# A change to a kernel

A Trainium2 kernel in raw Bass. Each change is traced through the code before it is run; then its result is given, and at the end why.

## The inputs

From the reference program:

~~~python
D_MODEL = 1024
BATCH = 1
SEQ = 256
DEPTH = 2
N_A_LAYERS = DEPTH // 2
N_B_LAYERS = DEPTH - N_A_LAYERS
D_FF = 2816
A_HEADS = 8
A_KEY_DIM = 128
A_VAL_DIM = D_MODEL // A_HEADS
A_FORGET_DIM = A_HEADS * A_KEY_DIM
A_VAL_WIDTH = A_HEADS * A_VAL_DIM
A_IN_WIDTH = 2 * A_FORGET_DIM + 2 * A_VAL_WIDTH
A_CHUNK = 64
B_WINDOWS = (128, 512, 2048)
B_DILATIONS = (1, 4, 16)
B_GROUPS = 3
B_HEADS = 16
B_HEAD_DIM = D_MODEL // B_HEADS
B_QKV_WIDTH = B_GROUPS * B_HEADS * B_HEAD_DIM
B_BLOCK = 128
NUM_BUCKETS = 32
MAX_DISTANCE = 2048
EPS = 1e-6
N_A_LAYERS_2 = DEPTH // 2
N_B_LAYERS_2 = DEPTH - N_A_LAYERS_2
HEAD_DIM = 64
SB_HEADS = D_MODEL // HEAD_DIM
SWA_Q_HEADS = D_MODEL // HEAD_DIM
SWA_KV_HEADS = 4
SWA_GROUP = SWA_Q_HEADS // SWA_KV_HEADS
WINDOW = 128
Q_BLOCK = 128
ROPE_THETA = 10000.0
RMS_EPS = 1e-6
FFN_RES_SCALE = 0.5
_drawn_inputs = setup_inputs
def setup_inputs(seed=0):
    out = dict(first_inputs(seed))
    for name, value in second_inputs(seed + 1).items():
        if name != "x":
            out[name + "_2"] = value
    return out
def setup_inputs(seed=0):
    import zlib
    import numpy as np
    out = dict(_drawn_inputs(seed))
    spreads = {}
    factors = {'k_gain': 3.381,
     'b_q_gain': 3.607,
     'ffn1_norm_2': 6.31,
     'mix_norm_2': 4.928,
     'ffn2_norm_2': 7.312,
     'kv_norm_2': 8.0,
     'swa_sinks_2': 166.074,
     'final_norm_2': 23.987}
    for name, (base, spread) in spreads.items():
        noise = np.random.default_rng([zlib.crc32(name.encode()), seed]).standard_normal(out[name].shape)
        drawn = base * np.exp(spread * noise) if base else spread * noise
        out[name] = __import__('jax').numpy.asarray(drawn.astype(out[name].dtype))
    for name, factor in factors.items():
        out[name] = (out[name] * factor).astype(out[name].dtype)
    return out
~~~

## The kernel

This version passes the check below. Parts that the changes do not touch are left out, as marked.

~~~python
import math
from contextlib import ExitStack
import numpy as np
import concourse.bass as bass
from concourse import mybir
ALU = mybir.AluOpType
ACT = mybir.ActivationFunctionType
AX = mybir.AxisListType
F32 = mybir.dt.float32
F32R = mybir.dt.float32r
I32 = mybir.dt.int32
P = 128
T = 256
D = 1024
KC = D // P
FF = 2816
FC = FF // P
FPAIRS = FC // 2
W2 = 2 * P
NPAIR = KC // 2
# ... lines 21 to 27 left out
GROUPS = 3
# ... lines 29 to 33 left out
SWAPPED = 1
A_HEADS = 8
LEVELS = 8
HALF_BLOCK = P // 2
# ... lines 38 to 40 left out
HALVES = {
    "k8": ((0, 4 * W2, 4), (4 * W2, 4 * W2, 4)),
    "k11": ((0, 6 * W2, 6), (6 * W2, 5 * W2, 5)),
}
SLOT = FC // 2 * W2
HALF = 6 * W2
# ... lines 47 to 54 left out
CONST_AT = {}
# ... lines 56 to 60 left out
def constants():
    c = np.zeros((P, CONST_COLS), np.float32)
    def put(name, value):
        at, width = CONST_AT[name]
        c[:value.shape[0], at:at + width] = value.reshape(value.shape[0], width)
# ... lines 66 to 78 left out
    for half in range(2):
# ... lines 80 to 89 left out
    half = HD // 2
# ... lines 91 to 103 left out
def build_program(nc, io, upto=None):
# ... lines 105 to 107 left out
    def sem(name):
        return ctx.enter_context(nc.semaphore(name))
# ... lines 110 to 113 left out
    fills = [NPAIR]
# ... lines 115 to 119 left out
    for layer in layers:
        if layer.startswith("ffn"):
            stage(f"up{layer[3:]}", "k8", 2 * FPAIRS)
            stage(f"down{layer[3:]}", "k11", 2 * NPAIR, 2)
        if layer == "hgrn":
            stage("hgrn", "k8", 4 * A_HEADS // 2)
        if layer == "dil":
            stage("dil", "k8", 3 * GROUPS * HEADS // 4)
        if layer == "stick":
            stage("stick", "k8", 3 * HEADS // 4)
        if layer == "swa_kv":
            stage("swa_kv", "k8", 2)
        if layer == "swa":
            stage("swa", "k8", HEADS // 4)
        if layer in ("hgrn", "dil", "stick", "swa"):
            stage(f"{layer}_out", "k8", NPAIR)
# ... lines 136 to 160 left out
    update_of = {name: e for e, (name, _) in enumerate(updates)}
    LAST = len(updates) - 1
    g_before, k_before = [], []
    for e in range(LAST + 1):
        g_before.append(KC * sum(u[0] == "g" for _, us in updates[:e] for u in us))
        k_before.append(KC * sum(u[0] == "k" for _, us in updates[:e] for u in us))
# ... lines 167 to 169 left out
    raw = sb("raw", [P, 4, HALF])
# ... lines 171 to 194 left out
    CONSTS = CONST_AT["hg_mask"][0]
    cst = sb("cst", [P, CONSTS])
# ... lines 197 to 199 left out
    q_gain = sb("q_gain", [P, GROUPS])
    lb = sb("lb", [P, A_HEADS])
    oml = sb("oml", [P, A_HEADS])
    ln_oml = sb("ln_oml", [P, A_HEADS])
    lbt = sb("lbt", [P, 4, A_HEADS])
    eps = sb("eps", [P, 1])
    sinks = sb("sinks", [P, HEADS])
    r = sb("r", [P, 2, T])
    ms = sb("ms", [P, T])
    ms_ln = sb("ms_ln", [P, T])
    r0 = sb("r0", [P, T])
    r_col = sb("r_col", [P, P])
    r_diag = sb("r_diag", [P, P])
    newton = sb("newton", [P, 2, T])
    sq = sb("sq", [P, 2 * T])
    acc = sb("acc", [P, 2 * T])
    sq_two = sb("sq_two", [P, 2 * T])
    sq_last = newton.rearrange("p c t -> p (c t)")
    squares_of = (acc, sq, sq_two, sq_last)
    def const(name):
        at, width = CONST_AT[name]
        return cst[:, at:at + width]
    flat = lambda t: t.rearrange("p c t -> p (c t)")
    ident, ones = const("ident"), const("ones")
    region = ExitStack()
    hT = sb("hT", [P, FC, 2, T], F32R, region)
    gate = sb("gate", [P, 2 * T], F32, region)
    gate_e = sb("gate_e", [P, 2 * T], F32, region)
    gate_s = sb("gate_s", [P, 2 * T], F32, region)
    gate_r = sb("gate_r", [P, 2 * T], F32, region)
    h = sb("h", [P, 2 * T], F32, region)
    kv_t = sb("kv_t", [P, 2 * T], F32, region)
    kv_c = sb("kv_c", [P, 2 * T], F32, region)
    kv_s = sb("kv_s", [P, 2 * T], F32, region)
    kdup = sb("kdup", [P, KV_HEADS, T], F32, region)
    v2 = sb("v2", [P, 2, KV_HEADS * HD], F32, region)
    rope = sb("rope", [P, 2, T], F32, region)
    swa_mask = sb("swa_mask", [P, T], F32, region)
    region.close()
    init = ExitStack()
    x_in = sb("x_in", [P, T // P, D], F32, init)
    rows_in = sb("rows_in", [P, P], F32, init)
    out_sb = sb("out_sb", [P, T // P, D], F32, init)
    init.close()
    bias_dram = nc.dram_tensor("bias_by_distance", (GROUPS * HEADS * P * ROW,), F32, kind="Internal").ap()
    ps = ctx.enter_context(nc.psum_tensor("ps", [P, 8, 2 * T], F32))
    UP_BANKS, DOWN_BANKS = (3, 0), (3, 5)
    X_BANKS = (0, 1, 5, 6)
    OUT_TURNED = (0, 1, 2, 7)
    BANK_LAST = 3
    BANK_SUM = 2
    OUT_BANKS = {"hgrn_out": (0, 1, 6, 7), "dil_out": (0, 1, 2, 6), "stick_out": (0, 1, 2, 5), "swa_out": (0, 1, 2, 6)}
    def out_before(name):
        return (NPAIR - 1) * [n for n in OUT_BANKS if n in stages].index(name)
    w_arrived = [sem(f"w_arrived{q}") for q in range(4)]
    hi_done = sem("hi_done")
    lo_done = sem("lo_done")
    slot_done = sem("slot_done")
    first_half_done = sem("first_half_done")
    evac_done = sem("evac_done")
# ... lines 260 to 266 stand in the diff
    aux_ready = sem("aux_ready")
    lb_steps = sem("lb_steps")
    lb_exp = sem("lb_exp")
    lb_ready = sem("lb_ready")
    eps_ready = sem("eps_ready")
    bias_in, bias_masked, bias_made, bias_copied, bias_stored = [sem(n) for n in ("bias_in", "bias_masked", "bias_made", "bias_copied", "bias_stored")]
    xhi_done = sem("xhi_done")
    xg_ready = sem("xg_ready")
    xk_ready = sem("xk_ready")
    sq_done = sem("sq_done")
    acc_done = sem("acc_done")
    ss_ready = sem("ss_ready")
    ms_ready = sem("ms_ready")
    ms_ln_done = sem("ms_ln_done")
    r0_ready = sem("r0_ready")
    newton_a = sem("newton_a")
    newton_b = sem("newton_b")
    r_ready = sem("r_ready")
    r_col_ready = sem("r_col_ready")
    gate_copied = sem("gate_copied")
    h_copied, h_made = sem("h_copied"), sem("h_made")
    gate_made = sem("gate_made")
    half_added = sem("half_added")
    gate_exp = sem("gate_exp")
    gate_den = sem("gate_den")
    gate_ln = sem("gate_ln")
    sig_ready = sem("sig_ready")
    gr_done = sem("gr_done")
    gs_done = sem("gs_done")
    hhi_done = sem("hhi_done")
    hT_ready = sem("hT_ready")
    out_ready = sem("out_ready")
    o_ready = sem("o_ready")
    final_y = sem("final_y")
    final_turned = sem("final_turned")
    final_copied = [sem(f"final_copied{t}") for t in range(T // P)]
    out_stored = sem("out_stored")
    def at(st, i, j):
        return st["base"] + j + 2 * i, st["base"] // 2 + i, j
    def ahead_of(st, i, j):
        n, n2, par = at(st, i, j)
        if isinstance(i, int):
            return n + 2, n2 + 1, par, kinds[n + 2] if n + 2 < len(kinds) else None
        return n + 2, n2 + 1, par, st["kind"]
    def first_to_last(eng, count, body):
        body(0)
        with eng.Fori(1, count - 1) as i:
            body(i)
        body(count - 1)
    def bank_of(fill):
        return ps[:, fill % 2, :]
    def pair(ap):
        return ap.rearrange("p (c t) -> p c t", c=2)
    def r_of(e):
        return r[:, e % 2:e % 2 + 1, :].broadcast_to([P, 2, T])
    def hidden(i, part):
        return hT[:, bass.ds(2 * i, 2), part, :]
    def wide(bank, part):
        return ps[:, bank:bank + 2, T * part:T * (part + 1)]
    x_flat = flat(x[:, :, :])
    xpair = lambda m: x_flat[:, 2 * T * m:2 * T * (m + 1)]
    operand = {"g": (xg_hi, xg_lo), "k": (xk_hi, xk_lo)}
    ffn_weights = [(io["ffn_w_in"][layer, k], io["ffn_w_out"][layer, k]) for layer in range(2) for k in range(2)]
    ffn_weights += [(io[f"ffn{k}_w_in_2"][layer], io[f"ffn{k}_w_out_2"][layer]) for layer in range(2) for k in (1, 2)]
    order = [name for name in stages if name in reads]
    before = dict(zip(order[1:], order))
# ... lines 333 to 368 left out
    HG_TICKS = HG_SLOTS + NPAIR
# ... lines 370 to 397 left out
    def hg_cols(hd):
        return slice(T * (hd % 2), T * (hd % 2 + 1))
# ... lines 400 to 427 left out
        sem(n) for n in ("dl_scored", "dl_biased", "dl_neg", "dl_exp", "dl_rd", "dl_sc0", "dl_sc1")]
# ... lines 429 to 432 left out
    DL_TICKS = DL_SLOTS + NPAIR
# ... lines 434 to 449 left out
    def dl_qk_number(t):
        u, j, _ = dl_slot(t)
# ... lines 452 to 461 left out
    def dl_rows(a, g):
        odd = (a + (g == SWAPPED)) % 2
        return slice(HD * odd, HD * (odd + 1))
# ... lines 465 to 476 left out
    sk_hi = sb("sk_hi", [P, 6 * T], F32R, region)
    sk_lo = sb("sk_lo", [P, 6 * T], F32R, region)
    region.close()
    sk_const = sem("sk_const")
    sk_hid, sk_lod = sem("sk_hid"), sem("sk_lod")
    sk_z, sk_abs, sk_ex, sk_ln, sk_spd, sk_sum, sk_wr = [sem(n) for n in ("sk_z", "sk_abs", "sk_ex", "sk_ln", "sk_spd", "sk_sum", "sk_wr")]
    sk_pv, sk_ohi = [sem(n) for n in ("sk_pv", "sk_ohi")]
    SK_UNITS = HEADS // 4
    SK_QK = 2 * SK_UNITS
    SK_SLOTS = SK_QK + SK_UNITS
    SK_TICKS = SK_SLOTS + NPAIR
    SK_BANK, SK_OUT = 2, 6
    sk_all = ps[:, SK_BANK:SK_BANK + 4, :].rearrange("p b n -> p (b n)")[:, T:7 * T]
    def sk_first(ap, odd):
        return ap[:, T + 2 * T * odd:3 * T + 2 * T * odd].rearrange("p (a t) -> p a t", a=2)
    def sk_second(ap, odd):
        return ap[:, 5 * T * odd:5 * T * odd + T].rearrange("p (a t) -> p a t", a=2)
    def sk_scores_at(t):
        return [u for u in range(SK_UNITS) if t == 2 * u + 2]
    def sk_sums_at(t):
        return [u for u in range(SK_UNITS) if t == 2 * u + 4]
    def sk_values_at(t):
        return [u for u in range(SK_UNITS) if t == SK_QK + u + 1]
    kv_rope_in = sem("kv_rope_in")
    kv_rot, kv_cos, kv_sin, kv_sum, kv_dup, kv_dupd = [
        sem(n) for n in ("kv_rot", "kv_cos", "kv_sin", "kv_sum", "kv_dup", "kv_dupd")]
    KV_ROT, KV_DUP = 6, 5
    def rope_of(which):
        return rope[:, which:which + 1, :].broadcast_to([P, 2, T])
    region = ExitStack()
    sw_t = sb("sw_t", [P, 2, 2 * T], F32, region)
    sw_c = sb("sw_c", [P, 2, 2 * T], F32, region)
    sw_q = sb("sw_q", [P, 2, 2 * T], F32, region)
    sw_s = sb("sw_s", [P, 2 * T], F32, region)
    sw_S = sb("sw_S", [P, 2, 6 * T], F32, region)
    sw_PT = sb("sw_PT", [P, 6 * T], F32, region)
    sw_max, sw_nmax, sw_sum, sw_sink, sw_den, sw_rcp = [
        sb(n, [P, 2, 2, 4], F32, region) for n in ("sw_max", "sw_nmax", "sw_sum", "sw_sink", "sw_den", "sw_rcp")]
    sw_oT = [sb(f"sw_oT{n}", [P, KC, T], F32R, region) for n in range(2)]
    region.close()
    sw_rot, sw_cos, sw_sin, sw_qr, sw_scored, sw_masked, sw_neg, sw_dm, sw_exp, sw_snk = [
        sem(n) for n in ("sw_rot", "sw_cos", "sw_sin", "sw_qr", "sw_scored", "sw_masked", "sw_neg", "sw_dm", "sw_exp", "sw_snk")]
    sw_dn, sw_rd, sw_sc0, sw_sc1, sw_turned, sw_PTd, sw_pv, sw_ohi, sw_even = [
        sem(n) for n in ("sw_dn", "sw_rd", "sw_sc0", "sw_sc1", "sw_turned", "sw_PTd", "sw_pv", "sw_ohi", "sw_even")]
    SW_UNITS = HEADS // 4
    SW_TICKS = SW_UNITS + NPAIR
    SW_BANK, SW_OUT = 3, 7
    def sw_scores(a, tile):
        c, odd = divmod(a, 2)
        return ps[:, SW_BANK + odd, T * c:T * (c + 1)] if tile else ps[:, SW_BANK + 2, P * a:P * (a + 1)]
    def sw_biased(u, a, tile):
        S = sw_S[:, u % 2, :]
        return S[:, T * a:T * (a + 1)] if tile else S[:, 4 * T + P * a:4 * T + P * (a + 1)]
    sw_turn = ps[:, SW_BANK:SW_BANK + 3, :].rearrange("p b n -> p (b n)")
    def sw_keys0(ap, a):
        return ap[:, T * a:T * (a + 1)]
    def sw_keys1(ap, a):
        return ap[:, 4 * T + P * a:4 * T + P * (a + 1)]
    def sw_at(t, offset):
        return [u for u in range(SW_UNITS) if u + offset == t]
# ... lines 537 to 543 stand in the diff
                sp.wait_ge(lo_done, 2 * n + half + 1)
                sp.dma_start(raw[:, 2 * par + half, :size].rearrange("p (k w) -> p k w", w=W2),
                             source(k, k + chunks)).then_inc(w_arrived[2 * par + half], 16)
                k += chunks
        def columns(w):
            v = w.rearrange("(k p) n -> p k n", p=P)
            return lambda col, k0=0: lambda a, b: v[:, k0 + a:k0 + b, bass.ds(col, W2)]
# ... lines 551 to 557 stand in the diff
            with sp.Fori(0, NPAIR) as i:
                load(*at(st, i, 0), "k11", w_out(i * W2))
                load(*at(st, i, 1), "k11", w_out(i * W2, FC // 2))
        def twos(name, col, skip=0, count=None):
            st = {**stages[name], "base": stages[name]["base"] + 2 * skip}
            w, first = col
            take = columns(w)
            with sp.Fori(0, (count or st["count"]) // 2) as i:
                for j in range(2):
                    load(*at(st, i, j), "k8", take(2 * W2 * i + (first + W2 * j)))
        def rows_of(name, w):
            st = stages[name]
            with sp.Fori(0, NPAIR // 2) as i:
                for j in range(2):
                    n, _, par = at(st, i, j)
                    for half in range(2):
                        sp.wait_ge(lo_done, 2 * n + half + 1)
                        sp.dma_start(raw[:, 2 * par + half, :D], w[bass.ds(4 * P * i + P * (2 * j + half), P), :]).then_inc(w_arrived[2 * par + half], 16)
        def two_units(name, sources):
            st = stages[name]
            per = len(sources)
            with sp.Fori(0, HEADS // 8) as v:
                for j, (w, first) in enumerate(2 * sources):
                    load(*at(st, per * v + j // 2, j % 2), "k8", columns(w)(2 * W2 * v + (first + W2 * (j // per))))
        def units(name, sources):
            st = stages[name]
            per = len(sources)
            with sp.Fori(0, HEADS // 4) as u:
                for j, (w, first) in enumerate(sources):
                    load(*at(st, per // 2 * u + j // 2, j % 2), "k8", columns(w)(W2 * u + first))
        for layer in layers:
            if layer.startswith("ffn"):
                ffn(int(layer[3:]))
            if layer == "hgrn":
                two_units("hgrn", [(io["a_w_in"][0], D * part) for part in range(3)])
                twos("hgrn", (io["a_w_in"][0], 3 * D), 3 * A_HEADS // 4, D // W2)
                rows_of("hgrn_out", io["a_w_out"][0])
            if layer == "dil":
                two_units("dil", [(w, D * g) for g in range(GROUPS) for w in (io["b_w_q"][0], io["w_kv"])]
                          + [(io["w_kv"], QKV + D * g) for g in range(GROUPS)])
                rows_of("dil_out", io["b_w_o"][0])
            if layer == "stick":
                units("stick", [(io["sb_w_qkv_2"][0], 0), (io["sb_w_qkv_2"][0], D)])
                twos("stick", (io["sb_w_qkv_2"][0], 2 * D), HEADS // 4, D // W2)
                rows_of("stick_out", io["sb_w_o_2"][0])
            if layer == "swa_kv":
                twos("swa_kv", (io["kv_w_2"], 0))
            if layer == "swa":
                twos("swa", (io["swa_w_q_2"][0], 0))
                rows_of("swa_out", io["swa_w_o_2"][0])
        for t in range(T // P):
            sp.wait_ge(final_copied[t], t + 1)
            sp.dma_start(io["out"][0, P * t:P * (t + 1), :], out_sb[:, t, :]).then_inc(out_stored, 16)
        sp.wait_ge(out_stored, 16 * (T // P))
    @block.tensor
    def _(pe):
        pe.sem_inc(slot_done, 2)
        pe.sem_inc(first_half_done, 2)
        def products(n, n2, par, kind, hi, lo, fill, bank, wait_x=None, mid=None):
            pe.wait_ge(evac_done, fill + 1)
            k = 0
            total = sum(chunks for _, _, chunks in HALVES[kind])
            for half, (_, _, chunks) in enumerate(HALVES[kind]):
                pe.wait_ge(lo_done, 2 * n + half + 5)
                for k in range(k, k + chunks):
                    if wait_x:
                        pe.wait_ge(wait_x[0], wait_x[1] + k + 1)
                    for m in range(2):
                        out = ps[:, bank, T * m:T * (m + 1)]
                        w = slice(W2 * k + P * m, W2 * k + P * (m + 1))
# ... lines 628 to 636 left out
        def value_products(n, n2, par, kind, hi, lo, fill, bank, mid=None):
            pe.wait_ge(evac_done, fill + 1)
            k = 0
            total = sum(chunks for _, _, chunks in HALVES[kind])
            for half, (_, _, chunks) in enumerate(HALVES[kind]):
                pe.wait_ge(lo_done, 2 * n + half + 5)
                for k in range(k, k + chunks):
                    for tt in range(T // P):
                        out, tok = ps[:, bank, W2 * tt:W2 * (tt + 1)], slice(P * tt, P * (tt + 1))
                        w = slice(W2 * k, W2 * (k + 1))
# ... lines 647 to 655 left out
        def wide_products(n, n2, par, kind, moving, fill, bank, waits, first=True, last=True, chunk0=0, mid=None):
# ... lines 657 to 659 left out
            total = sum(chunks for _, _, chunks in HALVES[kind])
            for half, (_, _, chunks) in enumerate(HALVES[kind]):
                pe.wait_ge(lo_done, 2 * n + half + 5)
                for k in range(k, k + chunks):
# ... lines 664 to 666 left out
                    for m in range(2):
                        out = ps[:, bank + m, :]
                        w = slice(W2 * k + P * m, W2 * k + P * (m + 1))
# ... lines 670 to 677 left out
        def sum_squares(e):
            pe.wait_ge(acc_done, NPAIR * (e + 1))
            nc.tensor.matmul(ps[:, BANK_SUM, 0:T], ones, acc[:, 0:T], start=True, stop=False)
            nc.tensor.matmul(ps[:, BANK_SUM, 0:T], ones, acc[:, T:2 * T], start=False, stop=True).then_inc(ss_ready, 1)
        def ffn(f):
            st, e = stages[f"up{f}"], reads[f"up{f}"]
            def body(i, waits):
                for j in range(2):
                    sums = waits and j == 1 and norms[f"up{f}"] != norms.get(before.get(f"up{f}"))
                    wide_products(*at(st, i, j), "k8", xg, st["fill"] + j + 2 * i, UP_BANKS[j], waits,
                                  mid=(lambda: sum_squares(e)) if sums else None)
            body(0, {k: (xg_ready, g_before[e] + k + 1) for k in range(KC)})
            with pe.Fori(1, FPAIRS) as i:
                body(i, {})
            st = stages[f"down{f}"]
            with pe.Fori(0, NPAIR // 2) as i:
                for m in range(2):
                    for j in range(2):
                        k0, k1 = FC // 2 * j, FC // 2 * (j + 1)
                        needs = {2 * q: (hT_ready, FPAIRS * f + q + 2) for q in range(FPAIRS) if k0 <= 2 * q + 1 and 2 * q < k1}
                        waits = {max(k - k0, 0): w for k, w in needs.items()}
                        wide_products(*at(st, 2 * i + m, j), "k11", hT, st["fill"] + m + 2 * i, DOWN_BANKS[m], waits,
                                      first=j == 0, last=j == 1, chunk0=FC // 2 * j)
        def out_slot(name, m, oT, o_base, mid):
            st = stages[name]
            n, par, banks = st["base"] + m, m % 2, OUT_BANKS[name]
            def chunk(k, c):
                out, w = ps[:, banks[c // 2], T * (c % 2):T * (c % 2 + 1)], slice(D * (k % 2) + P * c, D * (k % 2) + P * (c + 1))
# ... lines 706 to 710 left out
            for half in range(2):
                k = 2 * m + half
                pe.wait_ge(lo_done, 2 * n + half + 5)
                pe.wait_ge(o_ready, o_base + k + 1)
                if m < NPAIR - 1:
# ... lines 716 to 720 left out
            if m == NPAIR - 1:
# ... lines 722 to 730 left out
        def hgrn():
# ... lines 732 to 735 left out
            def late(t):
# ... lines 737 to 743 left out
                for hd in hg_heads(t, 4):
                    par, col = hd // 2 % 2, slice(P * (hd % 2), P * (hd % 2 + 1))
# ... lines 746 to 756 left out
                for hd in hg_heads(t, 3):
# ... lines 758 to 763 left out
                    for half in range(2):
# ... lines 765 to 772 left out
                        for n in range(2):
                            at0 = HG_OWN + P * half + HALF_BLOCK * n
                            own = slice(first + P * half + HALF_BLOCK * n, first + P * half + HALF_BLOCK * (n + 1))
                            nc.tensor.matmul(hg_all[HALF_BLOCK * n:HALF_BLOCK * (n + 1), at0:at0 + HALF_BLOCK], hg_k[:, par, own], hg_q[:, par, own],
# ... lines 777 to 783 left out
            for t in range(HG_TICKS):
                n = st["base"] + t
                if t < HG_QFI and t % 3 == 2:
                    value_products(n, n // 2, n % 2, "k8", xg_hi, xg_lo, st["fill"] + t, t % 2)
                elif t < HG_SLOTS:
                    products(n, n // 2, n % 2, "k8", xg_hi, xg_lo, st["fill"] + t, t % 2,
# ... lines 790 to 812 left out
        def dil():
            st, e, ek = stages["dil"], reads["dil"], reads["dil"] - 1
            def steps(point):
# ... lines 816 to 840 left out
                for hd in dl_due(point, DL_TURN):
# ... lines 842 to 848 left out
                    for g in range(GROUPS):
                        for out, own in ((T * g, dl_blocks(S, P)[:, g, :]), (T * g + P, dl_blocks(S, T)[:, g, 0:P]),
                                         (GROUPS * T + P * g, dl_blocks(S, T)[:, g, P:T])):
                            tr = nc.tensor.transpose(dl_ps[:, out:out + P], own, ident)
                    tr.then_inc(dl_turned, 1)
                for hd in dl_due(point, DL_SCORES):
# ... lines 855 to 861 left out
                    own, alone = ((hd, 0), (hd, SWAPPED)), ((hd, 2),)
                    if dl_paired(hd):
                        alone = () if a % 2 else ((hd, 2), (hd + 1, 2))
                    for pairs in (own, alone):
# ... lines 866 to 873 left out
            for t in range(DL_TICKS):
                if t < DL_SLOTS:
# ... lines 876 to 878 left out
                    if values:
                        value_products(n, n // 2, n % 2, "k8", hi, lo, st["fill"] + t, t % 2, mid=lambda: steps(2 * t))
                    else:
                        products(n, n // 2, n % 2, "k8", hi, lo, st["fill"] + t, t % 2,
# ... lines 883 to 890 left out
        def stick():
# ... lines 892 to 904 left out
            def late(t):
                for u in sk_scores_at(t):
# ... lines 907 to 911 left out
                    for c in range(2):
                        for scores, at0 in ((sk_first, 0), (sk_second, P)):
                            for odd in range(2):
                                rows, first = slice(HD * odd, HD * (odd + 1)), T * c + at0
# ... lines 916 to 936 left out
            for t in range(SK_TICKS):
                n = st["base"] + t
                if SK_QK <= t < SK_SLOTS:
                    value_products(n, n // 2, n % 2, "k8", xg_hi, xg_lo, st["fill"] + t, t % 2, mid=lambda: early(t))
                elif t < SK_SLOTS:
                    products(n, n // 2, n % 2, "k8", xg_hi, xg_lo, st["fill"] + t, t % 2,
# ... lines 943 to 950 left out
        def swa_kv():
            st, e = stages["swa_kv"], reads["swa_kv"]
            for j in range(2):
                if j == 0:
                    products(st["base"], st["base"] // 2, 0, "k8", xk_hi, xk_lo, st["fill"], 0, wait_x=(xk_ready, k_before[e]))
                    sum_squares(e)
                else:
                    value_products(st["base"] + 1, st["base"] // 2, 1, "k8", xk_hi, xk_lo, st["fill"] + 1, 1)
# ... lines 959 to 965 left out
        def swa():
# ... lines 967 to 972 left out
                    if u > 2:
                        pe.wait_ge(o_ready, 24 + 2 * (u - 2))
                    nc.tensor.matmul(ps[:, SW_OUT, :], const("rot"), sw_t[:, u % 2, :], start=True, stop=True).then_inc(sw_rot, 1)
                for u in sw_at(t, 3):
                    pe.wait_ge(sw_sc0, u + 1)
                    pe.wait_ge(sw_sc1, u + 1)
                    if u + 1 < SW_UNITS:
                        pe.wait_ge(sw_masked, 8 * (u + 2))
                    for a in range(4):
                        for tile in range(2):
                            nc.tensor.transpose(sw_keys0(sw_turn, a)[:, P * tile:P * (tile + 1)], sw_biased(u, a, tile)[:, 0:P], ident)
                        tr = nc.tensor.transpose(sw_keys1(sw_turn, a), sw_biased(u, a, 1)[:, P:T], ident)
                    tr.then_inc(sw_turned, 1)
            def late(t):
                for u in sw_at(t, 3):
                    pe.wait_ge(sw_PTd, u + 1)
                    if u:
                        pe.wait_ge(o_ready, 24 + 2 * u)
                    pe.wait_ge(sw_sin, min(u + 3, SW_UNITS))
                    for c in range(2):
                        for tile, probs in enumerate((sw_keys0, sw_keys1)):
                            for odd in range(2):
                                mm = nc.tensor.matmul(ps[HD * odd:HD * (odd + 1), SW_OUT, T * c + P * tile:T * (c + 1)],
                                                      v2[:, tile, HD * u:HD * (u + 1)], probs(sw_PT, 2 * c + odd),
                                                      start=c == 0 and tile == 0, stop=tile == 1, tile_position=(0, HD * odd),
                                                      skip_group_check=True)
                    mm.then_inc(sw_pv, 1)
                for u in sw_at(t, 1):
                    pe.wait_ge(sw_qr, u + 1)
                    if u > 1:
                        pe.wait_ge(sw_PTd, u - 1)
                    if u:
                        pe.wait_ge(sw_masked, 8 * u)
                    for a, tile in ((0, 0), (1, 1), (2, 0), (3, 1), (0, 1), (1, 0), (2, 1), (3, 0)):
                        c, odd = divmod(a, 2)
                        rows, first = slice(HD * odd, HD * (odd + 1)), T * c + P * tile
                        keys = T if tile else P
                        if (a, tile) == (1, 0):
                            pe.wait_ge(sw_even, u + 1)
                        mm = nc.tensor.matmul(sw_scores(a, tile), sw_q[rows, u % 2, first:first + P], kdup[rows, u, 0:keys],
                                              start=True, stop=True, tile_position=(rows.start, 0))
                        if (a, tile) == (2, 0):
                            mm.then_inc(sw_even, 1)
                    mm.then_inc(sw_scored, 1)
            pe.wait_ge(kv_dupd, 1)
            pe.wait_ge(evac_done, stages["swa_kv"]["fill"] + 1 + 3)
            for t in range(SW_TICKS):
                if t < SW_UNITS:
                    n = st["base"] + t
                    products(n, n // 2, n % 2, "k8", xg_hi, xg_lo, st["fill"] + t, t % 2,
                             wait_x=(xg_ready, g_before[e]) if t == 0 else None, mid=lambda: early(t))
                    if t == 0:
                        sum_squares(e)
                elif t < SW_UNITS + 2:
                    out_slot("swa_out", t - SW_UNITS, sw_oT, 24, lambda: early(t))
                else:
                    early(t)
                    out_slot("swa_out", t - SW_UNITS, sw_oT, 24, lambda: late(t))
                if t < SW_UNITS + 2:
                    late(t)
# ... lines 1033 to 1046 stand in the diff
            if layer == "hgrn":
                hgrn()
            if layer == "dil":
                dil()
            if layer == "stick":
                stick()
            if layer == "swa_kv":
                swa_kv()
            if layer == "swa":
                swa()
        def turned(chunks):
            for c in chunks:
                pe.wait_ge(final_y, c + 1)
                for t in range(T // P):
                    tr = nc.tensor.transpose(ps[:, OUT_TURNED[2 * t + c // 4], P * (c % 4):P * (c % 4 + 1)],
                                             fin[:, c, P * t:P * (t + 1)], ident)
            return tr
        def summed(squared, first):
            for t in range(T // P):
                for c in range(2):
                    mm = nc.tensor.matmul(ps[:, BANK_LAST, t:t + 1], squared[:, T * c + P * t:T * c + P * (t + 1)], ones[:, 0:1],
                                          start=first and t == 0 and c == 0, stop=not first and c == 1, skip_group_check=True)
            return mm
        turned(range(KC - 2))
        pe.wait_ge(acc_done, NPAIR * LAST + NPAIR - 1)
        summed(acc, True)
        pe.wait_ge(sq_done, (NPAIR - 1) * (LAST + 1))
        summed(sq_last, False).then_inc(ss_ready, 1)
        turned(range(KC - 2, KC)).then_inc(final_turned, 1)
# ... lines 1076 to 1084 stand in the diff
                return
            wider = isinstance(n, int) and n > 1 and kind == "k11" != kinds[n - 2]
            for half in halves:
                off, size, _ = HALVES[kind][half]
                act.wait_ge(slot_done if half or wider else first_half_done, n + 1)
                act.wait_ge(w_arrived[2 * par + half], 16 * n2 + 16)
                nc.scalar.activation(whi[:, par, off:off + size], raw[:, 2 * par + half, :size], ACT.Copy).then_inc(hi_done, 1)
        def high_x(e, m, fill):
            act.wait_ge(evac_done, fill + 3)
            for which, col in updates[e][1]:
                for c in range(2 * m, 2 * m + 2):
                    nc.scalar.activation(operand[which][0][:, c, :], x[:, c, :], ACT.Copy,
                                         scale=gains[:, col + c:col + c + 1]).then_inc(xhi_done, 1)
            act.wait_ge(acc_done, NPAIR * e)
            if m == 0 and e:
                act.wait_ge(ss_ready, e)
            nc.scalar.activation(squares_of[m][:, :], xpair(m), ACT.Square).then_inc(sq_done if m else acc_done, 1)
            for c in range(2 * m, 2 * m + 2) if e == LAST else ():
                col = GAIN["final_norm_2"] + c
                nc.scalar.activation(fin[:, c, :], x[:, c, :], ACT.Copy, scale=gains[:, col:col + 1]).then_inc(final_y, 1)
        def norm(e, cols=T):
            act.wait_ge(ms_ready, e + 1)
            nc.scalar.activation(ms_ln[:, 0:cols], ms[:, 0:cols], ACT.Ln).then_inc(ms_ln_done, 1)
            act.wait_ge(ms_ln_done, e + 1)
            nc.scalar.activation(r0[:, 0:cols], ms_ln[:, 0:cols], ACT.Exp, scale=-0.5).then_inc(r0_ready, 1)
        def stage_norm(name):
            if norms[name] != norms.get(before.get(name)):
                norm(norms[name])
        def ffn(f):
            st = stages[f"up{f}"]
            def body(i):
                p = FPAIRS * f + i
                split_high(*ahead_of(st, i, 0), (0,))
                first = isinstance(i, int) and i == 0
                act.wait_ge(slot_done, at(st, i, 0)[0] + 3)
                act.wait_ge(gr_done, p + 1)
                nc.scalar.activation(pair(gate[:, :]), wide(UP_BANKS[0], 0), ACT.Copy).then_inc(gate_copied, 1)
                split_high(*ahead_of(st, i, 0), (1,))
                if first:
                    stage_norm(f"up{f}")
                act.wait_ge(gate_made, p + 1)
                nc.scalar.activation(gate_e[:, :], gate[:, :], ACT.Exp, scale=-1.0).then_inc(gate_exp, 1)
                split_high(*ahead_of(st, i, 1), (0,))
                act.wait_ge(gate_den, p + 1)
                nc.scalar.activation(gate_e[:, :], gate_e[:, :], ACT.Ln).then_inc(gate_ln, 1)
                act.wait_ge(gate_ln, p + 1)
                nc.scalar.activation(gate_s[:, :], gate_e[:, :], ACT.Exp, scale=-1.0).then_inc(sig_ready, 1)
                act.wait_ge(slot_done, at(st, i, 1)[0] + 3)
                act.wait_ge(hT_ready, p + 1)
                nc.scalar.activation(pair(h[:, :]), wide(UP_BANKS[1], 0), ACT.Copy).then_inc(h_copied, 1)
                split_high(*ahead_of(st, i, 1), (1,))
                act.wait_ge(h_made, p + 1)
                nc.scalar.activation(hidden(i, 0), pair(h[:, :]), ACT.Copy).then_inc(hhi_done, 1)
            first_to_last(act, FPAIRS, body)
            st = stages[f"down{f}"]
            if f == 1:
                act.wait_ge(bias_stored, 16 * BIAS_STORES)
            for m in range(NPAIR):
                split_high(*ahead_of(st, m, 0))
# ... lines 1144 to 1146 left out
        def out_slot(name, m):
            st = stages[name]
            for pair_of in range(NPAIR) if m == NPAIR - 1 else ():
                high_x(update_of[name], pair_of, st["fill"] + pair_of)
            split_high(*ahead_of(st, m // 2, m % 2))
        def hgrn():
# ... lines 1153 to 1194 left out
            act.dma_start(hg_mask[:, :, :].rearrange("p l t -> p (l t)"), io["consts"][:, at_mask:at_mask + (LEVELS - 1) * P]).then_inc(hg_mask_in, 16)
            for t in range(HG_TICKS):
# ... lines 1197 to 1204 left out
                if t < HG_SLOTS:
# ... lines 1206 to 1220 left out
                    if j == 1:
# ... lines 1222 to 1234 left out
                        for a in range(2):
                            hd, cols = 2 * u + a, slice(T * a, T * (a + 1))
                            ex = nc.scalar.activation(hg_k[:, u % 2, cols], ck[:, cols], ACT.Exp, scale=-1.0, bias=ln_oml[:, hd:hd + 1])
                        ex.then_inc(hg_s, 1)
                        act.wait_ge(hg_s, 3 * u + 2)
                        for a in range(2):
                            hd, cols = 2 * u + a, slice(T * a, T * (a + 1))
                            lf = nc.scalar.activation(c[:, cols], c[:, cols], ACT.Ln, scale=oml[:, hd:hd + 1], bias=lb[:, hd:hd + 1])
# ... lines 1243 to 1245 left out
                    if j == 2:
# ... lines 1247 to 1251 left out
                        for tt in range(T // P):
                            op = nc.scalar.activation(hg_v[:, u % 2, tt, :], bank_of(st["fill"] + t)[:, W2 * tt:W2 * (tt + 1)], ACT.Copy,
# ... lines 1254 to 1331 left out
        def stick():
# ... lines 1333 to 1337 left out
            def late(t):
                for u in sk_scores_at(t):
# ... lines 1340 to 1344 left out
                    for odd in range(2):
                        own = slice(3 * T * odd, 3 * T * (odd + 1))
                        nc.scalar.activation(sk_e[:, own], sk_e[:, own], ACT.Ln, bias=1.0).then_inc(sk_ln, 1)
                    if u:
                        act.wait_ge(sk_sum, u)
                    for odd in range(2):
                        own = slice(3 * T * odd, 3 * T * (odd + 1))
                        act.wait_ge(sk_spd, 2 * u + odd + 1)
                        nc.scalar.activation(sk_hi[:, own], sk_sp[:, own], ACT.Copy).then_inc(sk_hid, 1)
# ... lines 1354 to 1369 left out
        def swa_kv():
            st = stages["swa_kv"]
            cos = CONST_AT["cos"][0]
            act.dma_start(rope[:, :, :].rearrange("p a t -> p (a t)"), io["consts"][:, cos:cos + 2 * T]).then_inc(kv_rope_in, 16)
            mask = CONST_AT["swa_mask"][0]
            act.dma_start(swa_mask[:, :], io["consts"][:, mask:mask + T]).then_inc(kv_rope_in, 16)
# ... lines 1376 to 1417 left out
        for half in range(2):
# ... lines 1419 to 1422 left out
        act.dma_start(cst[:, own:], io["consts"][:, own:CONSTS]).then_inc(const_late, 16)
        for name in GAIN:
            if name != "norm_gain":
                n = int(np.prod(io[name].shape)) // P
# ... lines 1427 to 1429 left out
        act.dma_start(aux_in[2 * A_HEADS:2 * A_HEADS + 1, :], io["a_out_gain"]).then_inc(late_arrived, 16)
        for n, name in enumerate(("k_gain", "b_q_gain")):
            src = bass.AP(io[name].tensor, 0, [[HD, GROUPS], [0, 2], [1, HD]])
            first = 2 * A_HEADS + 1 + GROUPS * n
            act.dma_start(aux_in[first:first + GROUPS, :].rearrange("g (a d) -> g a d", a=2), src).then_inc(late_arrived, 16)
        act.dma_start(sinks[:, :], bass.AP(io["swa_sinks_2"].tensor, 0, [[0, P], [1, HEADS]])).then_inc(late_arrived, 16)
        act.dma_start(rbx[0:BUCKETS, :], io["rel_bias"]).then_inc(bias_in, 16)
        at_onehot = CONST_AT["onehot"][0]
        act.dma_start(onehot[:, :], io["consts"][0:BUCKETS + 1, at_onehot:]).then_inc(bias_in, 16)
# ... lines 1439 to 1457 left out
    def _(dve):
        dve.sem_inc(lo_done, 4)
        dve.sem_inc(evac_done, 2)
        def split_low(n, n2, par, kind, halves=(0, 1)):
            if kind is None:
                return
            for half in halves:
                off, size, _ = HALVES[kind][half]
                dve.wait_ge(hi_done, 2 * n + half + 1)
                nc.vector.tensor_tensor(wlo[:, par, off:off + size], raw[:, 2 * par + half, :size],
                                        whi[:, par, off:off + size].bitcast(F32), ALU.subtract).then_inc(lo_done, 1)
# ... lines 1469 to 1483 left out
        def norm(e, between=None, cols=T, bank=BANK_SUM):
            dve.wait_ge(ss_ready, e + 1)
            nc.vector.tensor_scalar(ms[:, 0:cols], ps[:, bank, 0:cols], 1.0 / D, EPS, ALU.mult, ALU.add).then_inc(ms_ready, 1)
# ... lines 1487 to 1489 left out
            nc.vector.scalar_tensor_tensor(newton[:, 0, 0:cols], r0[:, 0:cols], -0.5, r0[:, 0:cols], ALU.mult, ALU.mult).then_inc(newton_a, 1)
            dve.wait_ge(newton_a, e + 1)
            nc.vector.tensor_tensor(newton[:, 1, 0:cols], newton[:, 0, 0:cols], ms[:, 0:cols], ALU.mult).then_inc(newton_b, 1)
            dve.wait_ge(newton_b, e + 1)
            nc.vector.scalar_tensor_tensor(r[:, e % 2, 0:cols], newton[:, 1, 0:cols], 1.5, r0[:, 0:cols], ALU.add, ALU.mult).then_inc(r_ready, 1)
# ... lines 1495 to 1514 left out
        def scaled_values(out, fill):
            for tt in range(T // P):
                op = nc.vector.tensor_scalar(out[:, tt, :], bank_of(fill)[:, W2 * tt:W2 * (tt + 1)], r_col[:, tt:tt + 1], None, ALU.mult)
            op.then_inc(evac_done, 1)
        def ffn(f):
            st, e = stages[f"up{f}"], reads[f"up{f}"]
            def body(i):
                p = FPAIRS * f + i
# ... lines 1523 to 1542 left out
            first_to_last(dve, FPAIRS, body)
            st, e = stages[f"down{f}"], update_of[f"down{f}"]
            for m in range(NPAIR):
                split_low(*ahead_of(st, m, 0))
                dve.wait_ge(slot_done, at(st, m, 1)[0] + 3)
                nc.vector.scalar_tensor_tensor(pair(xpair(m)), wide(DOWN_BANKS[m % 2], 1), 0.5, pair(xpair(m)), ALU.mult, ALU.add).then_inc(half_added, 1)
                dve.wait_ge(half_added, NPAIR * f + m + 1)
# ... lines 1550 to 1553 left out
        def out_slot(name, m):
            st, e = stages[name], update_of[name]
            for pair_of in range(NPAIR) if m == NPAIR - 1 else ():
                if pair_of < NPAIR - 1:
# ... lines 1558 to 1563 left out
            if m == NPAIR - 1:
                low_x(e, m)
            split_low(*ahead_of(st, m // 2, m % 2))
        def hgrn():
# ... lines 1568 to 1616 left out
            for t in range(HG_TICKS):
                if t < HG_SLOTS:
# ... lines 1619 to 1649 left out
                    else:
# ... lines 1651 to 1654 left out
                        for a in range(2):
                            cols = slice(T * a, T * (a + 1))
                            op = nc.vector.tensor_tensor_scan(c[:, cols], hg_keep[:, :], c[:, cols], 0.0, ALU.mult, ALU.add)
# ... lines 1658 to 1660 left out
                        for a in range(2):
                            hd, cols = 2 * u + a, slice(T * a, T * (a + 1))
                            nc.vector.scalar_tensor_tensor(ck[:, cols], ck[:, cols], ln_oml[:, hd:hd + 1], c[:, cols],
# ... lines 1664 to 1688 left out
        def dil():
            st, e, ek = stages["dil"], reads["dil"], reads["dil"] - 1
            def steps(point):
                slot = dl_projected(point)
                if slot is not None and not dl_slot(slot)[2]:
                    n, (u, j, _) = dl_qk_number(slot), dl_slot(slot)
# ... lines 1695 to 1713 left out
                for hd in dl_due(point, DL_SCALE):
# ... lines 1715 to 1717 left out
                    own = dl_S[:, hd % 2, 0:GROUPS * T]
                    nc.vector.tensor_scalar(own, own, dl_rcp[:, hd % 2, 1:2], None, ALU.mult).then_inc(dl_sc1, 1)
# ... lines 1720 to 1763 left out
        def stick():
            st, e = stages["stick"], reads["stick"]
            def late(t):
                for u in sk_scores_at(t):
                    for odd in range(2):
                        own = slice(3 * T * odd, 3 * T * (odd + 1))
                        dve.wait_ge(sk_ln, 2 * u + odd + 1)
                        nc.vector.scalar_tensor_tensor(sk_sp[:, own], sk_all[:, own], 0.0, sk_e[:, own], ALU.max, ALU.add).then_inc(sk_spd, 1)
                    if u:
                        dve.wait_ge(sk_sum, u)
                    for odd in range(2):
                        own = slice(3 * T * odd, 3 * T * (odd + 1))
                        dve.wait_ge(sk_hid, 2 * u + odd + 1)
                        nc.vector.tensor_tensor(sk_lo[:, own], sk_sp[:, own], sk_hi[:, own].bitcast(F32), ALU.subtract).then_inc(sk_lod, 1)
# ... lines 1778 to 1824 left out
        def swa():
# ... lines 1826 to 1857 left out
            def last(t):
                for u in sw_at(t, 2):
# ... lines 1860 to 1865 left out
                    own = sw_S[:, u % 2, 0:4 * T].rearrange("p (a k) -> p a k", a=4)
                    nc.vector.tensor_tensor(own, own, sw_rcp[:, u % 2, 1, :].unsqueeze(2).broadcast_to([P, 4, T]), ALU.mult).then_inc(sw_sc1, 1)
# ... lines 1868 to 1912 left out
        norm(LAST, cols=T // P, bank=BANK_LAST)
        dve.wait_ge(final_turned, 1)
        for half in range(2):
# ... lines 1916 to 1918 left out
    def _(pool):
        pool.sem_inc(gr_done, 1)
        pool.sem_inc(hT_ready, 1)
        def add_squares(e, m):
            pool.wait_ge(acc_done, NPAIR * e + m)
            pool.wait_ge(sq_done, (NPAIR - 1) * e + m)
            nc.gpsimd.tensor_tensor(acc[:, :], acc[:, :], squares_of[m][:, :], ALU.add).then_inc(acc_done, 1)
        def ffn(f):
            st, e = stages[f"up{f}"], reads[f"up{f}"]
            pool.wait_ge(r_ready, e + 1)
            with pool.Fori(0, FPAIRS) as i:
                p = FPAIRS * f + i
# ... lines 1931 to 1937 left out
            for m in range(1, NPAIR - 1 if update_of[f"down{f}"] == LAST else NPAIR):
                add_squares(update_of[f"down{f}"], m)
        def out_stage(name):
            for m in range(1, NPAIR):
# ... lines 1942 to 1979 left out
        def dil():
            st = stages["dil"]
            for point in range(2 * DL_TICKS):
                for hd in dl_due(point, DL_SCALE):
                    pool.wait_ge(dl_rd, hd + 1)
                    own = dl_S[:, hd % 2, GROUPS * T:]
                    nc.gpsimd.tensor_tensor(own, own, dl_rcp[:, hd % 2, 0:1].broadcast_to([P, GROUPS * P]), ALU.mult).then_inc(dl_sc0, 1)
# ... lines 1987 to 1994 left out
        def swa():
            st = stages["swa"]
            for u in range(SW_UNITS + 1):
# ... lines 1998 to 2002 left out
                if u:
                    pool.wait_ge(sw_rd, u)
                    own = sw_S[:, (u - 1) % 2, 4 * T:6 * T].rearrange("p (a k) -> p a k", a=4)
                    nc.gpsimd.tensor_tensor(own, own, sw_rcp[:, (u - 1) % 2, 0, :].unsqueeze(2).broadcast_to([P, 4, P]), ALU.mult).then_inc(sw_sc0, 1)
            out_stage("swa_out")
        for m in range(1, NPAIR):
# ... lines 2009 to 2035 left out
def kernel(**inputs):
# ... lines 2037 to 2042 left out
    arrays["consts"] = constants()
    io = {name: nc.dram_tensor(f"in_{name}", a.shape, F32, kind="ExternalInput").ap() for name, a in arrays.items()}
    io["out"] = nc.dram_tensor("out", (1, T, D), F32, kind="ExternalOutput").ap()
    build_program(nc, io)
    result = run_bass_kernel_spmd(nc, [{f"in_{name}": a for name, a in arrays.items()}], core_ids=[0])
    return result.results[0]["out"]
~~~

## The check

Each version is built for the chip and then run in the instruction-level simulator with its race detector on. The run must end, and the outputs must be finite and agree with the reference within bounds. A version can fail by a data race, a semaphore race, a deadlock, NaN or inf, wrong values, a read of memory that it has not written, or a refusal by the build. The simulator fills memory that was never written with NaN and refuses most reads of bytes that still belong to an earlier tile.

## Change 1, to the kernel above

~~~diff
--- before.py
+++ after.py
@@ -260,7 +260,8 @@
     const_in = sem("const_in")
     const_late = sem("const_late")
     rows_arrived, late_arrived, late_turned = sem("rows_arrived"), sem("late_arrived"), sem("late_turned")
-    x_arrived = sem("x_arrived")
+    x_arrived = [sem(f"x_arrived{m}") for m in range(NPAIR)]
+    ones_in = sem("ones_in")
     x_turned = sem("x_turned")
     rows_turned = sem("rows_turned")
     gains_ready = sem("gains_ready")
@@ -537,7 +538,21 @@
     block = ctx.enter_context(nc.Block())
     @block.sync
     def _(sp):
-        sp.dma_start(x_in[:, :, :], io["x"].rearrange("b (t p) d -> p (b t) d", p=P)).then_inc(x_arrived, 16)
+        def load_x(m):
+            cols = slice(2 * P * m, 2 * P * (m + 1))
+            sp.dma_start(x_in[:, :, cols], io["x"].rearrange("b (t p) d -> p (b t) d", p=P)[:, :, cols]).then_inc(x_arrived[m], 16)
+        def first_load(half):
+            _, size, chunks = HALVES["k8"][half]
+            w = ffn_weights[0][0].rearrange("(k p) n -> p k n", p=P)
+            sp.wait_ge(lo_done, half + 1)
+            sp.dma_start(raw[:, half, :size].rearrange("p (k w) -> p k w", w=W2),
+                         w[:, chunks * half:chunks * (half + 1), 0:W2]).then_inc(w_arrived[half], 16)
+        load_x(0)
+        load_x(1)
+        first_load(0)
+        load_x(2)
+        load_x(3)
+        first_load(1)
         def load(n, n2, par, kind, source):
             k = 0
             for half, (_, size, chunks) in enumerate(HALVES[kind]):
@@ -551,7 +566,9 @@
         def ffn(f):
             w_in, w_out = [columns(w) for w in ffn_weights[f]]
             st = stages[f"up{f}"]
-            with sp.Fori(0, FPAIRS) as i:
+            if f == 0:
+                load(*at(st, 0, 1), "k8", w_in(FF))
+            with sp.Fori(1 if f == 0 else 0, FPAIRS) as i:
                 load(*at(st, i, 0), "k8", w_in(i * W2))
                 load(*at(st, i, 1), "k8", w_in(i * W2 + FF))
             st = stages[f"down{f}"]
@@ -1033,14 +1050,15 @@
         pe.wait_ge(const_in, 16)
         pe.wait_ge(rows_arrived, 16)
         nc.tensor.transpose(ps[:, BANK_SUM, 0:FIRST_ROWS], rows_in[0:FIRST_ROWS, :], ident[0:FIRST_ROWS, 0:FIRST_ROWS]).then_inc(rows_turned, 1)
-        pe.wait_ge(x_arrived, 16)
         for m in range(NPAIR):
+            pe.wait_ge(x_arrived[m], 16)
             for c in range(2):
                 for t in range(T // P):
                     tr = nc.tensor.transpose(ps[:, X_BANKS[m], T * c + P * t:T * c + P * (t + 1)],
                                              x_in[:, t, P * (2 * m + c):P * (2 * m + c + 1)], ident)
             tr.then_inc(x_turned, 1)
         pe.wait_ge(gains_ready, 1)
+        pe.wait_ge(ones_in, 16)
         for layer in layers:
             if layer.startswith("ffn"):
                 ffn(int(layer[3:]))
@@ -1076,9 +1094,10 @@
     @block.scalar
     def _(act):
         own = CONST_AT["blk64"][0]
-        act.dma_start(cst[:, 0:own], io["consts"][:, 0:own]).then_inc(const_in, 16)
         rows = lambda name, n: bass.AP(io[name].tensor, 0, [[P, n], [1, P]])
+        act.dma_start(cst[:, 0:P], io["consts"][:, 0:P]).then_inc(const_in, 16)
         act.dma_start(rows_in[0:FIRST_ROWS, :], rows("norm_gain", FIRST_ROWS)).then_inc(rows_arrived, 16)
+        act.dma_start(cst[:, P:own], io["consts"][:, P:own]).then_inc(ones_in, 16)
         nc.scalar.preload_act_table_set("natural_log_exp_and_others")
         def split_high(n, n2, par, kind, halves=(0, 1)):
             if kind is None:
~~~

### Trace

1. Hunks in diff order.
 - Semaphores: `x_arrived` becomes a list of four, and `ones_in` is new.
 - SP start: one DMA of `x_in` becomes four column pieces. `first_load(0)` and `first_load(1)` are interleaved, writing `raw[:, 0]` and `raw[:, 1]` and incrementing `w_arrived[0]` and `w_arrived[1]`.
 - SP `ffn`: for `f == 0`, the pair-0 second slot is loaded before a loop that starts at 1.
 - PE: `x_arrived[m]` is waited for inside the m loop, and `ones_in` after `gains_ready`.
 - ACT: the DMA of `cst[:, 0:own]` becomes `cst[:, 0:P]` (on `const_in`) and `cst[:, P:own]` (on `ones_in`), with the rows DMA between them.

2. Coverage of `x_in`. `cols = slice(2 * P * m, 2 * P * (m + 1))` gives 0:256, 256:512, 512:768 and 768:1024, together D = 1024. The PE reads `x_in[:, t, P * (2 * m + c):P * (2 * m + c + 1)]`. For m=0 that is 0:128 and 128:256; for m=2, 512:640 and 640:768; for m=3, 768:896 and 896:1024. Each read lies in the piece of its own m, for both t, since the DMA takes the whole middle dimension. The source view `p (b t) d` with b=1 is [128, 2, 1024], sliced to [128, 2, 256], equal to the destination. The last dimension stays contiguous.

3. Could the completion of one piece stand in for another? Each piece has its own semaphore with a single increment of 16, and `pe.wait_ge(x_arrived[m], 16)` asks for the full 16. The Trainium skill's DMA page says only the full count means that all data landed, and warns about two DMAs in flight sharing one semaphore. There is no sharing here.

4. Does a printed consumer still use `x_arrived` as one semaphore? The only printed wait was the removed `pe.wait_ge(x_arrived, 16)`. Other readers of x go through `x_turned`, whose increments after each m are unchanged. The left-out lines cannot be checked for another use.

5. `first_load` against the generic load. For slot n=0, n2=0, par=0, `load` waits `lo_done >= 2 * n + half + 1`, which is 1 and 2. It writes `raw[:, 2 * par + half, :size]` and increments `w_arrived[2 * par + half]`. `first_load` waits `half + 1`, writes `raw[:, half, :size]` and increments `w_arrived[half]`. Size is 4*256 = 1024 and chunks is 4 for both halves, so the sources are chunks 0:4 and 4:8. Columns are 0:256, the same as `w_in(0)`. The view `(k p) n -> p k n` matches `columns`. Weights `ffn_weights[0][0]` are those of `ffn(0)`. Identical.

6. Could SP block in `first_load` before pieces 2 and 3 are issued? DVE opens with `dve.sem_inc(lo_done, 4)`, which has no wait before it in its printed block. Waits for 1 and 2 are met at once. Nothing in that increment depends on x, so no cycle arises.

7. The loop in `ffn(0)`, by hand. First comes `load(*at(st, 0, 1), ...)`: n = base+1 = 1, n2 = 0, par = 1, waits `lo_done >= 3` and 4, writes `raw[:, 2]` and `raw[:, 3]`, increments `w_arrived[2]` and `w_arrived[3]` to 16, with columns FF:FF+256. The loop then runs i = 1..10. At i=1, slot 2 waits for 5 and 6, and slot 3 for 7 and 8. At i=5 they are slots 10 and 11, waiting for 21, 22 and 23, 24. At i=10, slots 20 and 21 wait for 41 to 44, columns 2560:2816 and the same plus FF. That makes 22 slots with the first load, equal to `2 * FPAIRS`. ACT expects `16 * n2 + 16`: for slots 0 and 1 it is 16, for slots 2 and 3 it is 32, and each semaphore receives one increment per pair in that order. No slot is doubled or missing.

8. This counting needs base 0 for `up0` and `ffn0` first in `layers`. The definition of `layers` is left out. `first_load` uses `half + 1` and `ffn_weights[0]`, which fit exactly if `ffn0` opens the program; the bias-store wait at `f == 1` and the gain setup before the layers point the same way. For f = 1 and later the conditional gives `Fori(0, FPAIRS)` as before.

9. Are constant indices legal in `bass.ds(col, W2)`? `hidden(i, part)` uses `bass.ds(2 * i, 2)` with i=0 and i=10 as plain integers through `first_to_last`, so `ds` with integers builds. A loop starting at 1 appears as `pe.Fori(1, FPAIRS)`.

10. Can the weight DMA into `raw` race with `x_in`? `raw` is allocated outside `region` and `init`, while `x_in` is in `init`, so they have separate bytes. The ffn buffer that shares bytes with `x_in`, `hT`, is written after products. Those need normalised x operands that come through evacuation of all X banks, and every transpose reading `x_in` precedes those products on the PE. The change only moves the arrival earlier or per piece.

11. PSUM. The transposes for m go to `X_BANKS[m]` = 0, 1, 5, 6, as before, each bank written only before its `x_turned` increment. `rows_in` goes to bank 2. Waiting between m values adds gaps but no new overlapping pair.

12. The constants. After `const_in`, only `cst[:, 0:P]` has landed. PE then transposes with `ident[0:FIRST_ROWS, ...]` and `ident`. This asks whether ident occupies columns 0:P. The filling of `CONST_AT` is left out, so its place cannot be shown; the name `ones_in` for P:own fits ident first and ones after it.

13. First PE reader of `ones`: `sum_squares` inside `ffn(0)`, and later `summed`. Both follow `pe.wait_ge(ones_in, 16)` in the PE's program, which precedes `for layer in layers`. Between `const_in` and that wait only transposes with ident are printed. Does another engine read P:own on the strength of `const_in`? `ones` appears printed only as a matmul operand; in `cst`, the constants from `blk64` on arrive under `const_late`, whose DMA still starts at `own`. `own` is defined before its uses.

14. Can `ones_in` fail to arrive? Its DMA is issued by ACT at its head, with no wait in front. The rows DMA before it does not block issue. Two column ranges of `cst`, 0:P and P:own, are disjoint, so no two DMAs write the same bytes.

15. Semaphore supply: the diff adds 3 + 1 = 4. The printed declarations plus a generous allowance for the hgrn and dil groups come to under 200, against the 256 on the core, of which some are reserved. No SBUF growth.

16. Weighing. No printed line shows an uncovered read, doubled count or cycle. The riskiest new access is the PE read of `ones` in `sum_squares`, closed by `pe.wait_ge(ones_in, 16)`. Next is `ident` under the narrower `const_in`, which rests on the left-out layout with ident at columns 0:P. Should that layout differ, a race or unwritten read would come first. The forecast is that the version passes.

Verdict before the run: it passes the check (chance of passing: 92 in 100).

### Result

The version passed the check. It also gave the right result on a Trainium2 chip.

## Why change 1 passed

A near version deadlocked:

~~~text
DeadlockException: Deadlock detected!
simulate(): machine quiescent with 8 timeline(s) still parked — deadlock:
  Core 0: ACT waits for SP, SP waits for DVE, DVE waits for ACT.
  The program has branches, so an instruction said to be still to come may never run.
  Core 0: ACT is stuck at I-11310 (Activation, kernel.py:1110): w_arrived0 (Sem100) is 160 and must be >= 176. SP I-129 (DMACopy, kernel.py:560) would add 16, but comes 1 instruction after I-17568, where SP is stuck; 35 more instructions would add to it.
[cut]
~~~

From that version to this one:

~~~diff
--- before.py
+++ after.py
@@ -569,5 +569,5 @@
             if f == 0:
                 load(*at(st, 0, 1), "k8", w_in(FF))
-            with sp.Fori(1 if f == 0 else 0, FPAIRS - (f == 0)) as i:
+            with sp.Fori(1 if f == 0 else 0, FPAIRS) as i:
                 load(*at(st, i, 0), "k8", w_in(i * W2))
                 load(*at(st, i, 1), "k8", w_in(i * W2 + FF))
~~~

The easiest place to break is the count of loads after the first pair is pulled out of the loop. ACT waits for `16 * n2 + 16` on each `w_arrived` semaphore, so every slot needs exactly one DMA for each of its two halves.

`first_load` fills slot 0, and `load(*at(st, 0, 1), "k8", w_in(FF))` fills slot 1. `sp.Fori(1 if f == 0 else 0, FPAIRS)` has an exclusive end: it runs i = 1 to 10 and fills slots 2 to 21. That is 22 slots, `2 * FPAIRS`.

The near version ended at `FPAIRS - (f == 0)` = 10, so i stopped at 9 and slots 20 and 21 were never loaded. `w_arrived0` received 1 + 9 = 10 increments, 160. ACT needed 176 for slot 20, as the message says.

The message does not name the semaphore on which SP is stuck. Likely it is `lo_done`. The next load is slot 22, whose first half waits for 45, while `dve.sem_inc(lo_done, 4)` plus two increments for each of slots 0 to 19 gives 44. DVE waits for ACT's split of slot 20, which closes the cycle.

The rule comes from the code, and the message's 160 against 176 confirms it. The passing version also gave the right result on the chip.

The trace in hindsight. The forecast was right. Step 7 decided it: i = 1..10, slots 2 to 21, waits 41 to 44 at the last trip, and 22 slots in all recount correctly.

One side statement is false. Step 10 says the products "need normalised x operands"; `high_x` scales x by `gains` only, and `r` is computed separately from the sum of squares. The ordering argument does not need it.

Step 8 rested on the left-out definition of `layers`, step 12 on the left-out filling of `CONST_AT`, step 4 on unseen readers, and step 15 on a guessed allowance for semaphores. The pass settles these as far as this kernel goes.

To carry over. When the first trip of a DMA loop is peeled off, move the start only, check whether the loop's second argument is an end or a count, and compare the total increments per semaphore with the consumer's last wait value.
